# A change to a kernel

A Trainium2 kernel in raw Bass. Each change is traced through the code before it is run; then its result is given, and at the end why.

## The inputs

From the reference program:

~~~python
D_MODEL = 1024
BATCH = 1
SEQ = 256
DEPTH = 1
D_MIX = D_MODEL
GLA_HEADS = 4
GLA_DV = (D_MIX // 2) // GLA_HEADS
GLA_DK = GLA_DV // 2
GLA_LOWRANK = 16
GLA_TAU = 16.0
GLA_CHUNK = 16
ATT_HEADS = 8
ATT_HD = (D_MIX - GLA_HEADS * GLA_DV) // ATT_HEADS
DILATIONS = ((128, 1), (512, 4), (2048, 16))
ATT_BLOCK = 128
N_GROUPS = 4
EXPERTS_PER_GROUP = 8
N_EXPERTS = N_GROUPS * EXPERTS_PER_GROUP
TOP_K = 2
D_FF_EXPERT = 512
MOE_BLOCK = 128
EPS = 1e-6
GLA_QK = GLA_HEADS * GLA_DK
GLA_V = GLA_HEADS * GLA_DV
ATT_W = ATT_HEADS * ATT_HD
IN_SIZES = (GLA_QK, GLA_QK, GLA_V, GLA_V, GLA_LOWRANK, ATT_W, ATT_W, ATT_W)
IN_SPLITS = tuple(sum(IN_SIZES[:i + 1]) for i in range(len(IN_SIZES) - 1))
IN_COLS = sum(IN_SIZES)
CTX_LEN = 256
GRID_W = 64
CHUNK = 64
HG_DK = 128
HG_HEADS = D_MODEL // HG_DK
HG_DV = D_MODEL // HG_HEADS
HG_FDIM = HG_HEADS * HG_DK
HG_VDIM = HG_HEADS * HG_DV
ML_HEADS = 4
ML_DV = D_MODEL // ML_HEADS
ML_DK = ML_DV // 2
ML_QKDIM = ML_HEADS * ML_DK
def setup_inputs(seed=0):
    out = dict(first_inputs(seed))
    for name, value in second_inputs(seed + 1).items():
        if name != "x":
            out[name + "_2"] = value
    return out
def setup_inputs(seed=0):
    import zlib
    import numpy as np
    out = dict(_drawn_inputs(seed))
    spreads = {}
    factors = {'router_group_b': 6.566,
     'router_expert_b': 3.429,
     'ctx_2': 2.771,
     'b_ada_2': 2.693,
     'norm1_g_2': 8.0,
     'norm2_g_2': 11.787,
     'hg_lb_logits_2': 6.852,
     'hg_norm_g_2': 8.0,
     'ml_conv_b_2': 64.0,
     'ml_norm_g_2': 44.694,
     'b_group_2': 20.003,
     'b_router_2': 46.504,
     'final_norm_g_2': 7.995,
     'ml_conv_w_2': 6.702}
    for name, (base, spread) in spreads.items():
        noise = np.random.default_rng([zlib.crc32(name.encode()), seed]).standard_normal(out[name].shape)
        drawn = base * np.exp(spread * noise) if base else spread * noise
        out[name] = jnp.asarray(drawn.astype(out[name].dtype))
    for name, factor in factors.items():
        out[name] = (out[name] * factor).astype(out[name].dtype)
    return out
~~~

## The kernel

This version passes the check below. Parts that the changes do not touch are left out, as marked.

~~~python
from contextlib import ExitStack, contextmanager
import concourse.bass as bass
from concourse import mybir
ALU = mybir.AluOpType
ACT = mybir.ActivationFunctionType
AX_X = mybir.AxisListType.X
F32 = mybir.dt.float32
I32 = mybir.dt.int32
U8 = mybir.dt.uint8
P = 128
D = 1024
T = 256
TT = T // P
KD = D // P
EPS = 1e-6
BANK = 512
LEVELS = (1, 2, 4, 8, 16, 32, 64)
GH, GDK, GDV, GLR = 4, 64, 128, 16
AH, AHD = 8, 64
HH, HDK, HDV = 8, 128, 128
# ... lines 21 to 24 left out
FF = 512
# ... lines 26 to 30 left out
        self.sem, self.n = sem, 0
# ... lines 32 to 38 left out
def phase(nc, tag):
    sems = []
    with ExitStack() as st:
        def sb(name, shape, dt=F32):
            return st.enter_context(nc.sbuf_tensor(tag + name, shape, dt))
        def sem(name):
            sems.append(nc.alloc_semaphore(tag + name))
            return sems[-1]
# ... lines 47 to 49 left out
def setup(nc, stack):
    c = Core()
    c.nc = nc
    def sb(name, shape, dt=F32):
        return stack.enter_context(nc.sbuf_tensor(name, shape, dt))
    c.ring = sb("weight_ring", [P, 6, KD * FF])
    c.h = sb("residual", [P, TT, D])
    c.ident = sb("ident", [P, P])
    c.ones = sb("ones", [P, P])
# ... lines 59 to 61 left out
    c.modc = sb("modulation_columns", [P, 2, 2 * KD])
# ... lines 63 to 68 left out
    c.egain, c.eshift = (sb("expert_" + x, [P, 2, KD]) for x in ("gain", "shift"))
    c.ps = stack.enter_context(nc.psum_tensor("ps", [P, 8, BANK], F32))
    c.vch = Chain(stack.enter_context(nc.semaphore("vector_steps")))
    c.ach = Chain(stack.enter_context(nc.semaphore("scalar_steps")))
    c.pch = Chain(stack.enter_context(nc.semaphore("pool_steps")))
    def arrivals(tag, n):
        return [stack.enter_context(nc.semaphore(f"{tag}{i}")) for i in range(n)]
    c.s_e1, c.s_e2 = arrivals("experts_1_in", 7), arrivals("experts_2_in", 10)
    c.s_m2 = arrivals("mixer_2_in", 4)
    c.s_small = stack.enter_context(nc.semaphore("small_in"))
    c.s_gain = stack.enter_context(nc.semaphore("expert_gain_in"))
# ... lines 80 to 82 left out
    c.S = c.states[:, 0:2 * D].rearrange("p (d n) -> p d n", d=2)
# ... lines 84 to 89 left out
def both_ways(eng, dst, src, sem):
    nonc = dict(allow_slow_non_contiguous=True)
    eng.dma_start(dst[:, 0, :], by_col(src), **nonc).then_inc(sem, 16)
    eng.dma_start(dst[:, 1, :], src.rearrange("o (p k) -> p (o k)", k=KD), **nonc).then_inc(sem, 16)
# ... lines 94 to 112 left out
def piece(c, slot, n=FF, k=KD):
    return c.ring[:, slot, 0:k * n].rearrange("p (k n) -> p k n", k=k)
def load_one(c, sp, sems, u, which, W, e=None, third=None):
    e = bass.ds(u, 1) if e is None else e
    slot = 3 * u + which
# ... lines 118 to 121 left out
    dst = c.ring[:, slot, :] if u < 2 else third[:, which, :]
    sp.dma_start(dst.rearrange("p (o n) -> p o n", o=1), src).then_inc(sems[slot], 16)
def load_cols(c, sp, sems, slot, w, a):
    sp.dma_start(piece(c, slot), w[0, :, a:a + 512].rearrange("(k p) n -> p k n", p=P)).then_inc(sems[slot], 16)
# ... lines 126 to 128 left out
def mixer1(c, t, mod):
# ... lines 130 to 136 stand in the diff
        gcol = sb("gcol", [P, KD])
# ... lines 138 to 154 left out
        AT = sb("AT", [P, GH, 4, P])
        cnt = sb("cnt", [P, TT, T])
        add = sb("add", [P, TT, T])
# ... lines 158 to 163 left out
        catG, catA = nT[:, 0:4], nT[:, 4:8]
        mc = sb("mod_c", [P, KD, 2])
        mcs = sb("mod_silu", [P, KD, 64])
        mpart = sb("mod_part", [P, BANK])
# ... lines 168 to 176 stand in the diff
        Mf = M[:].rearrange("p x c n -> p (x c n)")
        dist, part = Mf[:, 0:T].bitcast(I32), Mf[:, T:2 * T].bitcast(I32)
        junk = Dl[:].rearrange("p x c n -> p (x c n)")
        s_x, s_gain, s_lrw, s_gn = [sem(f"x_in{i}") for i in range(TT)], sem("gain_in"), sem("lowrank_in"), sem("gla_gain_in")
        s_w = [sem(f"w_in{i}") for i in range(6)]
# ... lines 182 to 191 left out
        s_PT, s_PTe, s_pv, s_pvtk = (sem(x) for x in ("PT_done", "PT_ready", "pv_done", "pv_taken"))
# ... lines 193 to 199 stand in the diff
               [("N", 4, 0), ("N", 4, 1), ("N", 5, 0), ("N", 5, 1)]
        NJ = len(jobs)
# ... lines 202 to 208 stand in the diff
            slots.append(slots[read_order[x - 6]])
        for s_, x in zip((3, 4, 0, 1, 2, 5), [WO, WO + 1] + read_order[NX - 6:]):
            label[slots[x]] = s_
        slots = [label[s_] for s_ in slots]
        nth = [slots[:x].count(slots[x]) + 1 for x in range(NX)]
        def has_come(x):
            return s_w[slots[x]], 16 * nth[x]
        def read(x):
            return (s_proj, done_with[x]) if x < 6 else (s_mpart, x - ADA + 1)
        block = st.enter_context(nc.Block())
        @block.sync
        def _(sp):
# ... lines 221 to 223 left out
            def load(x, w, a):
                if x >= 6:
                    sp.wait_ge(*read(read_order[x - 6]))
                sp.dma_start(piece(c, slots[x]), w[0, :, a:a + 512].rearrange("(k p) n -> p k n", p=P)).then_inc(s_w[slots[x]], 16)
# ... lines 228 to 241 left out
        def _(pool):
# ... lines 243 to 247 left out
            pool.dma_start(mc[:, :, 0], t["c_2"].rearrange("o (k p) -> p (o k)", p=P), allow_slow_non_contiguous=True).then_inc(s_mc, 16)
            pool.dma_start(mc[:, :, 1], t["c_ctx_2"].rearrange("(k p) -> p k", p=P), allow_slow_non_contiguous=True).then_inc(s_mc, 16)
            pool.iota(col, [[1, P]], base=0, channel_multiplier=0).then_inc(s_iota, 1)
            pool.iota(row, [[0, P]], base=0, channel_multiplier=1).then_inc(s_iota, 1)
            pool.memset(c.ones[:], 1.0).then_inc(s_iota, 1)
            pool.wait_ge(s_stat, 1)
            pool.wait_ge(s_zero, 1)
            pool.tensor_tensor(stat[:, 1, 0:TT], stat[:, 0, 0:TT], c.neg_half[:, 0:TT], ALU.pow).then_inc(s_rstd, 1)
# ... lines 256 to 262 stand in the diff
            both_ways(pool, c.egain, t["norm2_g"], c.s_gain)
# ... lines 264 to 267 left out
        def _(pe):
            pe.wait_ge(s_ident, 1)
            pe.wait_ge(s_n, 2)
            for b in range(4):
                for q in range(4):
                    k, tt = 2 * b + q // 2, q % 2
                    last = pe.transpose(ps[:, b, q * P:(q + 1) * P], n[:, tt, k * P:(k + 1) * P], c.ident[:])
                last.then_inc(s_tr, 1)
            def project(j, ks=range(KD)):
                kind, x, i = jobs[j]
                bank = 4 + j % 2
                if j >= 2 and ks[0] == 0:
                    pe.wait_ge(s_evac, j - 1)
                if kind in "TN" and i == 0:
                    pe.wait_ge(*has_come(x))
                w = piece(c, slots[x]) if kind in "TN" else None
                if kind == "z":
                    pe.wait_ge(s_evac, LR)
                    pe.wait_ge(s_lrw, 96)
                    last = pe.matmul(ps[:, bank, 0:T], w_gate[:, i * P:(i + 1) * P], lrT[:], start=True, stop=True)
                else:
                    if kind == "lr":
                        pe.wait_ge(s_lrw, 96)
                    for k in ks:
# ... lines 292 to 294 left out
                        if kind == "T":
                            last = pe.matmul(ps[:, bank, 0:T], w[:, k, i * P:(i + 1) * P], nT[:, k, :], start=first, stop=end)
                        elif kind == "N":
                            last = pe.matmul(ps[:, bank, :], nT[:, k, i * P:(i + 1) * P], w[:, k, :], start=first, stop=end)
                        else:
                            j4 = k % 4
                            last = pe.matmul(ps[32 * j4:32 * j4 + 32, bank, 0:T], w_lr[:, k, :], nT[:, k, :], start=(k < 4), stop=(k >= 4))
                if kind == "z" or ks[-1] == KD - 1:
                    last.then_inc(s_proj, 1)
            def scores(it, heads, bank):
                w = (it + 1) * P
                for a in heads:
                    r = slice((a % 2) * 64, (a % 2) * 64 + 64)
                    q = (a - heads[0]) // 2
                    last = pe.matmul(ps[:, bank + a % 2, q * w:(q + 1) * w], aqT[r, a // 2, it * P:(it + 1) * P],
                                     akT[r, a // 2, 0:w], start=True, stop=True)
                last.then_inc(s_S, 1)
            def p_transposes(g):
# ... lines 313 to 318 left out
                for q in range(4):
                    last = pe.transpose(ps[:, g % 4, q * P:(q + 1) * P], src[:, half * 4 + q, jt * P:(jt + 1) * P], c.ident[:])
                last.then_inc(s_PT, 1)
            def weighted_values():
                pe.wait_ge(s_PTe, len(PT_GROUPS))
                pe.wait_ge(s_evac, NJ)
                for hh in range(4):
                    for it in range(TT):
                        for jt in range(it + 1):
                            for par in range(2):
# ... lines 329 to 331 left out
                                last = pe.matmul(ps[par * 64:par * 64 + 64, 4 + hh // 2, at:at + P], av[:, jt, a * AHD:(a + 1) * AHD], p,
                                                 start=(jt == 0), stop=(jt == it))
                    if hh % 2:
                        last.then_inc(s_pv, 1)
            def level(l):
# ... lines 337 to 343 left out
                for hh in range(2):
                    for tile in range(TT if l < NLV else 1):
                        for par in range(2):
# ... lines 347 to 355 left out
                            last = pe.matmul(o, a, b, start=True, stop=True)
                last.then_inc(s_A, 1)
            def mod_piece(i):
                pe.wait_ge(*has_come(ADA + i))
# ... lines 360 to 366 stand in the diff
                    j = k % 4
                    last = pe.matmul(ps[32 * j:32 * j + 32, 7, :], mcs[:, k, 32 - 2 * i:64 - 2 * i], w[:, k, :],
                                     start=(i == 0 and k < 4), stop=(i == NP_ - 1 and k >= 4), skip_group_check=True)
                last.then_inc(s_mpart, 1)
            def mod_total():
                pe.wait_ge(s_mptk, 1)
                for q in range(4):
# ... lines 374 to 381 stand in the diff
            pe.wait_ge(s_evac, 8)
# ... lines 383 to 388 left out
            mod_piece(0)
            for j in range(11, 16):
                project(j)
            mod_piece(1)
# ... lines 393 to 395 left out
            mod_piece(2)
            project(17)
            level(0)
            mod_piece(3)
# ... lines 400 to 425 stand in the diff
                    for jt in range(i2 + 1):
# ... lines 427 to 445 stand in the diff
                    last = pe.transpose(ps[:, 2 + tt, k * P:(k + 1) * P], n[:, tt, k * P:(k + 1) * P], c.ident[:])
                last.then_inc(s_ctr, 1)
            for tt in range(TT):
                pe.wait_ge(s_cT, tt + 1)
                for half in range(2):
                    merge(tt, half, range(4)).then_inc(s_mix, 1)
        @block.scalar
        def _(act):
            link = lambda ins: c.ach(act, ins)
            nonc = dict(allow_slow_non_contiguous=True)
            act.dma_start(gcol[:], t["norm1_g"].rearrange("o (k p) -> p (o k)", p=P), **nonc).then_inc(s_gain, 16)
# ... lines 457 to 464 left out
            act.activation(n[:, 1, :], h[:, 1, :], ACT.Copy, scale=stat[:, 1, 1:2]).then_inc(s_n, 1)
            act.wait_ge(s_gain, 16)
# ... lines 467 to 471 left out
            def take(j):
                kind, x, i = jobs[j]
                bank = 4 + j % 2
# ... lines 475 to 499 left out
            act.activation(mcs[:, :, 32:34], mc[:], ACT.Silu).then_inc(s_mcs, 1)
# ... lines 501 to 512 left out
            for g, (it, jt, half) in enumerate(PT_GROUPS):
# ... lines 514 to 516 left out
                act.activation(dst, ps[:, g % 4, :].rearrange("p (a n) -> p a n", a=4), ACT.Copy).then_inc(s_PTe, 1)
# ... lines 518 to 524 stand in the diff
            level(5)
            take(20)
            level(6)
            for b in range(2):
                act.wait_ge(s_pv, b + 1)
# ... lines 530 to 549 stand in the diff
            dve.memset(w_lr[:], 0.0).then_inc(s_lrz, 1)
# ... lines 551 to 563 left out
            dve.wait_ge(s_gain, 16)
# ... lines 565 to 682 left out
def context(c, t, sb, sem, nT, sq, wide):
    ps = c.ps
# ... lines 685 to 698 left out
    nth, used = {}, {6: 0, 7: 0}
# ... lines 700 to 710 left out
    half = sb("ctx_w", [P, 2, KD * 256])
# ... lines 712 to 738 left out
    s_w, s_row = [sem(f"ctx_w_in{i}") for i in range(2)], [sem(f"ctx_row_in{i}") for i in range(2)]
# ... lines 740 to 772 left out
        for tt in range(TT):
# ... lines 774 to 778 left out
        for tt in range(TT):
# ... lines 780 to 932 left out
        link = lambda ins: c.vch(dve, ins)
# ... lines 934 to 936 left out
        link = lambda ins: c.vch(dve, ins)
# ... lines 938 to 1016 left out
def moe(c, t, w, last):
    nc, ps, h = c.nc, c.ps, c.h
    with phase(nc, w["tag"]) as (st, sb, sem):
# ... lines 1020 to 1023 left out
        mod, ready = w.get("mod"), w.get("ready")
# ... lines 1025 to 1030 left out
        if ready:
            nT, sq = third[:, 1, 0:KD * T].rearrange("p (k n) -> p k n", k=KD), third[:, 0, 0:D]
        else:
            nT = sb("nT", [P, KD, T])
# ... lines 1035 to 1062 left out
        slot = sb("slot", [P, 2, TT])
# ... lines 1064 to 1096 left out
        s_table, s_pad, s_part, s_ptk = sem("block_table"), sem("router_padded"), sem("logit_parts"), sem("parts_taken")
# ... lines 1098 to 1416 left out
        def _(dve):
# ... lines 1418 to 1617 left out
            for tt in range(TT):
                dst = n[:, tt, :]
# ... lines 1620 to 1629 stand in the diff
        NLV = len(LEVELS) + 1
# ... lines 1631 to 1634 left out
        S, C, mctx, lb, oml = c.S, c.C, c.mctx, c.lb, c.oml
        by_k = lambda v: v.rearrange("p (k n) -> p k n", k=KD)
        nT, nTp = by_k(c.three[:, 2, 0:KD * T]), by_k(c.three[:, 2, KD * T:])
        yaT, Vb = by_k(c.three[:, 1, 0:KD * T]), c.three[:, 1, KD * T:]
        Qb = c.three[:, 0, :]
        qT = yaT
        FT = sb("FT", [P, 4128 + 2048])
        misc = sb("misc", [P, 1536])
# ... lines 1643 to 1647 left out
        AT = s5.rearrange("p (a q n) -> p a q n", a=HH, q=4)
# ... lines 1649 to 1660 left out
        LI, LF, az, MM = (FT[0:MH, 4128 + 512 * i:4128 + 512 * i + 512].rearrange("p (d n) -> p d n", d=2) for i in range(4))
        raw = FT[0:16, 4128 + 1536:4128 + 1536 + T]
# ... lines 1663 to 1666 left out
        gate_m = Qb[:, 0:2 * D].rearrange("p (t n) -> p t n", t=TT)
        y_m = Qb[:, 2 * D:4 * D].rearrange("p (t n) -> p t n", t=TT)
# ... lines 1669 to 1674 stand in the diff
        yT = FT[:, 0:2048].rearrange("p (a n) -> p a n", a=KD)
        tmp = FT[:, 2080:2592].rearrange("p (b n) -> p b n", b=2)
        g1, hx = FT[:, 2592:3616], FT[:, 3616:4128]
        RW = 2 * NE
        hT, spare = nT, nTp[:].rearrange("p k n -> p (k n)")
# ... lines 1680 to 1686 left out
        nbT = sb("nbT", [P, 3, HH])
# ... lines 1688 to 1692 left out
        cols = s5[:, 3872:3920].rearrange("p (q t d a) -> p q t d a", q=3, t=TT, d=2)
# ... lines 1694 to 1699 stand in the diff
        s_lbd, s_q, s_qtk, s_p, s_ptk, s_e, s_f, s_kd = (sem(a) for a in (
# ... lines 1701 to 1711 left out
        s_rw, s_rpad, s_shw, s_shp, s_rb, s_rwg = (sem("router_" + a) for a in ("in", "padded", "shift_wide", "shift_done", "bias_in", "scaled"))
# ... lines 1713 to 1718 left out
        def queries_of(l, x, tile):
            L = 2 ** (l - 1)
            at = Qm[:, 0, x, tile * P:(tile + 1) * P]
            runs = [[2 * L, P // (2 * L)], [HH * T + L, 2], [1, L]]
            return bass.AP(at.tensor, at.offset, [list(at.ap[0])] + [r_ for r_ in runs if r_[1] > 1])
        munits = [(d, a) for a in range(MH) for d in range(2)]
        FILL = (3, 3, 3, 3, 3, 3, 3, 3)
# ... lines 1726 to 1736 stand in the diff
                return s_p, 4 * (p - 2) + 4
            if p < 10:
                return s_t, 2 * (p - 6) + 2
            if p < 12:
                return s_x, 4 * (p - 10) + 4
            if p < 16:
                return s_v, 2 * (p - 12) + 2
            if p < 22:
                return s_fl, 4 * (p - 16) + 4
            return s_B, 4 * (p - 22) + 4
# ... lines 1747 to 1754 stand in the diff
            load_one(c, sp, c.s_e2, 2, 0, W, third=c.three)
# ... lines 1756 to 1768 left out
        def _(pool):
            link = lambda ins: c.pch(pool, ins)
            b = t["b_in_2"]
            def bias_row(q):
                a = M2_PIECES[(6, 7, 8, 9, 12, 13, 14, 15)[q]][1]
                pool.dma_start(bv[:, q % 2, :], row_view(b, a, a + 512)).then_inc(s_bv[q % 2], 16)
            pool.tensor_scalar(mcol[:, 1, :], c.modc[:, 0, KD:2 * KD], 1.0, None, ALU.add).then_inc(s_gm, 1)
# ... lines 1776 to 1781 stand in the diff
            link(pool.memset(tri[:], 1.0))
# ... lines 1783 to 1787 left out
            pool.wait_ge(s_nTd, 4)
# ... lines 1789 to 1795 stand in the diff
            pool.wait_ge(s_iM, 4)
# ... lines 1797 to 1802 left out
            pool.tensor_tensor(stat[:, 1, :], stat[:, 0, :], c.neg_half[:], ALU.pow).then_inc(s_yr, 1)
# ... lines 1804 to 1810 stand in the diff
                bias_row(q)
# ... lines 1812 to 1818 left out
            pool.tensor_tensor(halves, c.ident[:, 0:RW], c.ident[:, RW:P], ALU.add).then_inc(s_rpad, 1)
            pool.wait_ge(c.s_gain, 3 * GAIN)
# ... lines 1821 to 1826 stand in the diff
            pool.tensor_tensor(c.egain[:], c.egain[:], escale, ALU.mult).then_inc(s_eg, 1)
# ... lines 1828 to 1838 left out
        def _(pe):
# ... lines 1840 to 1853 left out
            def forget(j):
                w = arrived(pe, 2 + j // 4) if j % 4 == 0 else piece(c, slot_of(2 + j // 4))
                if j < 4:
                    pe.wait_ge(s_qtk, j + 1)
                else:
                    pe.wait_ge(s_ptk, j - 3)
                for k in range(KD):
                    mm = pe.matmul(ps[:, 4 + j % 4, 0:T], w[:, k, (j % 4) * P:(j % 4 + 1) * P], nT[:, k, :], start=(k == 0), stop=(k == KD - 1))
                mm.then_inc(s_p, 1)
# ... lines 1863 to 1870 stand in the diff
                    mm = pe.matmul(ps[:, 6 + j % 2, :], nT[:, k, tile * P:(tile + 1) * P], w[:, k, :], start=(k == 0), stop=(k == KD - 1))
                mm.then_inc(s_t, 1)
            def unit(m):
# ... lines 1874 to 1876 left out
                else:
                    pe.wait_ge(s_M, 2 * (l - 1) + hg + 1)
                    if l < NLV:
                        pe.wait_ge(s_km, 12 + 4 * hg if l == 1 else 2 * HH + 2 * (l - 2) + hg + 1)
                if m >= 3:
                    pe.wait_ge(s_Atk, m - 2)
                for q in range(4):
                    x = hg * 4 + q
                    for tile in range(TT):
# ... lines 1886 to 1889 left out
                        elif l < NLV:
                            a, b = (K1 if l == 1 else Km)[:, x, this], queries_of(l, x, tile)
                        else:
# ... lines 1893 to 1902 stand in the diff
                if 0 < s_ < NU // 2 - 1:
                    tokens(s_)
            def qk(j):
                w = arrived(pe, 10 + j // 4) if j % 4 == 0 else piece(c, slot_of(10 + j // 4))
# ... lines 1907 to 1939 left out
            def values(j):
                i, tile = 12 + j // 2, j % 2
                w = arrived(pe, i) if tile == 0 else piece(c, slot_of(i))
                if j >= 4:
                    pe.wait_ge(s_vtk, j - 3)
                elif j == 1:
                    pe.wait_ge(s_xtk, 8)
                for k in range(KD):
                    mm = pe.matmul(ps[:, j % 4, :], nTp[:, k, tile * P:(tile + 1) * P], w[:, k, :], start=(k == 0), stop=(k == KD - 1))
                mm.then_inc(s_v, 1)
# ... lines 1950 to 1957 left out
            for j in range(2, 6):
                values(j)
            pe.wait_ge(s_ex, 3)
            pe.wait_ge(s_ya, 4)
            for q, src in enumerate((LI, az, LF)):
                for tile in range(TT):
                    for d in range(2):
# ... lines 1965 to 1970 stand in the diff
                if a:
# ... lines 1972 to 1980 left out
            def filler(f):
                i, j = divmod(f, 4)
                w = arrived(pe, 16 + i) if j == 0 else piece(c, slot_of(16 + i))
                if f >= 2:
                    pe.wait_ge(s_flt, f - 1)
                rhs = nT if i < 4 else yaT
# ... lines 1987 to 1989 left out
            pe.wait_ge(s_qk, 1)
# ... lines 1991 to 1996 stand in the diff
                if m + 1 < len(munits):
# ... lines 1998 to 2080 left out
        def _(act):
            act.activation(n[:, 1, :], h[:, 1, :], ACT.Copy, scale=c.hsq[:, 1:2]).then_inc(s_n1, 1)
            act.wait_ge(s_gm, 2)
            for b in (0, 2):
                act.wait_ge(s_tr, b + 1)
                for k in (2 * b, 2 * b + 1):
                    act.activation(nT[:, k, :], ps[:, b, (k % 2) * T:(k % 2 + 1) * T], ACT.Identity,
                                   scale=mcol[:, 0, k:k + 1], bias=c.modc[:, 0, k:k + 1]).then_inc(s_nTa, 1)
            act.wait_ge(s_n, 1)
            act.wait_ge(s_r1, 1)
# ... lines 2091 to 2096 stand in the diff
                act.activation(K1[:, a, d::2], K[:, d, a, d::2], ACT.Copy).then_inc(s_km, 1)
            for j in range(8):
                act.wait_ge(s_q, j + 1)
                act.activation(qT[:, j, :], ps[:, (j + 4) % 8, 0:T], ACT.Silu, bias=bT[:, 0, j:j + 1]).then_inc(s_qtk, 1)
            for j in range(2 * HH):
                d, a = divmod(j, HH)
# ... lines 2103 to 2105 left out
                act.activation(K[:, d, a, :], z, ACT.Sigmoid, scale=-1.0, bias=nbT[:, 1 + d, a:a + 1]).then_inc(s_ptk, 1)
                if j >= 2:
# ... lines 2108 to 2113 stand in the diff
                    act.wait_ge(s_kr, 2 * (l - 2) + hg + 1)
                    hs = slice(hg * 4, hg * 4 + 4)
                    halves = lambda v: v.rearrange("p c (b s e) -> p (c b) s e", s=2, e=2 ** (l - 1))
                    for d in range(2):
                        ins = act.activation(halves(Km[:, hs, :])[:, :, d, :], halves(K[:, d, hs, :])[:, :, d, :], ACT.Copy)
# ... lines 2119 to 2121 left out
            act.activation(gate, gate_in, ACT.Silu).then_inc(s_silu, 1)
# ... lines 2123 to 2131 left out
            act.activation(LI, ps[0:MH, 0, :].rearrange("p (d n) -> p d n", d=2), ACT.Copy).then_inc(s_rows, 1)
            act.activation(LF, ps[0:MH, 4, :].rearrange("p (d n) -> p d n", d=2), ACT.Copy).then_inc(s_rows, 1)
# ... lines 2134 to 2144 left out
            for b in range(4):
                act.wait_ge(s_ytr, b + 1)
# ... lines 2147 to 2152 stand in the diff
                d, a = munits[m]
# ... lines 2154 to 2167 left out
            for m, (d, a) in enumerate(munits):
                for tile in range(TT):
# ... lines 2170 to 2173 left out
                    act.activation(r[:, e % 2, :], ps[:, 5 + 2 * (e % 2), 0:VW], ACT.Copy, scale=cols[:, 1, tile, d, a:a + 1]).then_inc(s_r, 1)
# ... lines 2175 to 2182 left out
            for b in (0, 2):
                act.wait_ge(s_ymt, b + 1)
                for x in range(2):
                    act.activation(ybT[:, 2 * b + x, :].rearrange("p (r q) -> p q r", r=ROWS),
                                   ps[:, 4 + b, x * T:(x + 1) * T].rearrange("p (q r) -> p q r", r=ROWS), ACT.Copy).then_inc(s_yb, 1)
# ... lines 2188 to 2195 left out
            for g in range(3):
                half, tile = divmod(g, 2)
                act.wait_ge(s_hT, g + 1)
                act.activation(hT[:, 4 * half:4 * half + 4, tile * P:(tile + 1) * P], ps[:, g, :].rearrange("p (k n) -> p k n", k=4),
                               ACT.Copy).then_inc(s_hca, 1)
# ... lines 2201 to 2203 left out
        def _(dve):
# ... lines 2205 to 2213 left out
            def forget(j):
                d, a = divmod(j, HH)
                dve.wait_ge(s_e, j + 1)
                dve.wait_ge(s_ptk, j + 1)
# ... lines 2218 to 2266 left out
            def tokens(j):
# ... lines 2268 to 2274 left out
                if tile == 1:
                    dve.wait_ge(s_ttk, j + 1)
                    dve.tensor_copy(mark[:], c.ones[:, 0:1]).then_inc(s_bvu, 1)
            def gather_A(m):
                l, hg = hunits[m]
                dve.wait_ge(s_A, m + 1)
                for tile in range(TT):
                    src = ps[:, 2 * (m % 3) + tile, :].rearrange("p (a n) -> p a n", a=4)
                    mask = c.mask_d[:] if l == DIAG else c.mask_x[:, min(l, NLV - 1) - 1, :]
                    if l == NLV:
                        ins = dve.tensor_copy(AT[:, heads(hg), 1 + tile, :], src)
# ... lines 2286 to 2299 stand in the diff
            scale(2)
# ... lines 2301 to 2334 left out
            one = c.ones[0:MH, 0:1].to_broadcast([MH, T])
# ... lines 2336 to 2340 left out
            for d in range(2):
                u = rev(LI[:, d, :], d)
# ... lines 2343 to 2348 stand in the diff
                    yv = y[:, tile, hg * 512:hg * 512 + 512]
# ... lines 2350 to 2366 left out
            def values(j):
                q, tile = j // 2, j % 2
                if tile == 0:
                    dve.wait_ge(s_bv[q % 2], 16 * (2 + q // 2) + 16)
                dve.wait_ge(s_v, j + 1)
                if j < 4:
                    dst = Vm[:, tile, 2 * q:2 * q + 2, 0:MDV]
                    dve.tensor_tensor(dst, ps[:, j % 4, :].rearrange("p (a n) -> p a n", a=2),
                                      bv[:, q % 2, :].rearrange("p (a n) -> p a n", a=2), ALU.add).then_inc(s_vtk, 1)
                else:
                    dst = gate_m[:, tile, (q - 2) * 512:(q - 2) * 512 + 512]
                    dve.tensor_tensor(dst, ps[:, j % 4, :], bv[:, q % 2, :], ALU.add).then_inc(s_vtk, 1)
                if tile == 1 and q < 2:
# ... lines 2380 to 2391 stand in the diff
            dve.wait_ge(s_ctk, 1)
            values(6)
            values(7)
# ... lines 2395 to 2454 left out
            dve.wait_ge(s_flt, NF)
# ... lines 2456 to 2461 stand in the diff
                link(dve.tensor_tensor(tmp[:, j % 2, :], pre[:, 1, j, :], ps[:, j % 4, 0:T], ALU.mult))
# ... lines 2463 to 2487 left out
def two_blocks(nc, t, mod):
    with ExitStack() as stack:
        c = setup(nc, stack)
        mixer1(c, t, mod)
        with ExitStack() as st:
# ... lines 2493 to 2495 left out
            c.three = st.enter_context(nc.sbuf_tensor("expert_set_2", [P, 3, KD * FF], F32))
            mixer2(c, t, mod)
            moe(c, t, dict(EXPERTS_2, sets=3, gains=3 * GAIN, mod=mod[0:1, :], sems=c.s_e2, late=(), ready=1), True)
# ... lines 2499 to 2504 left out
def kernel(**inputs):
# ... lines 2506 to 2516 left out
    mod = nc.dram_tensor("modulation_rows", (2, 6 * 1024), _mybir.dt.from_np(_np.dtype("float32"))).ap()
# ... lines 2518 to 2520 left out
~~~

## The check

Each version is built for the chip and then run in the instruction-level simulator with its race detector on. The run must end, and the outputs must be finite and agree with the reference within bounds. A version can fail by a data race, a semaphore race, a deadlock, NaN or inf, wrong values, a read of memory that it has not written, or a refusal by the build. The simulator fills memory that was never written with NaN and refuses most reads of bytes that still belong to an earlier tile.

## Change 1, to the kernel above

~~~diff
--- before.py
+++ after.py
@@ -130,7 +130,7 @@
     nc, ps, h = c.nc, c.ps, c.h
     with phase(nc, "m1_") as (st, sb, sem):
         NLV = len(LEVELS) + 1
-        NP_ = 6 * D // BANK
+        NP_ = 2 * D // BANK
         n = sb("n", [P, TT, D])
         nT = sb("nT", [P, KD, T])
         sq = sb("sq", [P, D])
@@ -168,9 +168,7 @@
         pick = sb("mod_pick", [P, 32])
         brow = sb("mod_bias_rows", [2 * KD, P])
         each = sb("mod_each", [2 * KD, 4, 4, 2])
-        brow2 = sb("mod_later_bias", [KD, BANK])
         mask_f = sb("mask_f", [P, 7, P], U8)
-        mrow = sb("mod_rows", [KD, BANK])
         flat = lambda x: x[:].rearrange("p a n -> p (a n)")
         col, row, xor = (flat(az)[:, i * P:(i + 1) * P].bitcast(I32) for i in range(3))
         gt, high = (flat(zT)[:, i * P:(i + 1) * P].bitcast(I32) for i in range(2))
@@ -193,7 +191,6 @@
         s_cat, s_ctr, s_cT, s_mix = (sem(x) for x in ("cat_ready", "cat_transposed", "catT_ready", "mix_done"))
         s_mc, s_mz, s_mcs, s_pick, s_mb = (sem("mod_" + x) for x in ("c_in", "zeroed", "silu", "pick", "bias_in"))
         s_mpart, s_mptk, s_msum, s_modc = (sem("mod_" + x) for x in ("part", "part_taken", "sum", "cols"))
-        s_mout = sem("mod_out")
         w_cols = [1552, 2064, 0, 1024, 512, 2576]
         jobs = [("T", 0, i) for i in range(4)] + [("T", 1, i) for i in range(4)] + [("T", 2, i) for i in range(4)] + \
                [("lr", None, 0), ("N", 3, 0), ("z", None, 0), ("z", None, 1), ("N", 3, 1)] + \
@@ -202,7 +199,7 @@
         LR, Z1 = 13, 16
         done_with = [max(j + 1 for j, job in enumerate(jobs) if job[1] == x) for x in range(6)]
         ADA, WO, NX = 6, 6 + NP_, 8 + NP_
-        read_order = [0, 1, ADA, 2, ADA + 1, 3, ADA + 2, ADA + 3, 4, ADA + 4, ADA + 5, 5] + [ADA + i for i in range(6, NP_)]
+        read_order = [0, 1, ADA, 2, ADA + 1, 3, ADA + 2, ADA + 3, 4, 5]
         label = {}
         slots = list(range(6))
         for x in range(6, NX):
@@ -256,7 +253,6 @@
             for tt in range(TT):
                 pool.iota((dist, part)[tt], [[-1, T]], base=tt * P, channel_multiplier=1).then_inc(s_dist, 1)
             pool.dma_start(brow[:], t["b_ada_2"][:, 0:2 * D].rearrange("o (k p) -> (o k) p", p=P)).then_inc(s_mb, 16)
-            pool.dma_start(brow2[:], t["b_ada_2"][:, 2 * D:6 * D].rearrange("o (i n) -> (o i) n", n=BANK)).then_inc(s_mb, 16)
             pool.dma_start(gn[:], row_view(t["gla_norm_g"], 0, GDV)).then_inc(s_gn, 16)
             pool.memset(AT[:], 0.0).then_inc(s_AT0, 1)
             pool.wait_ge(s_proj, 9)
@@ -360,7 +356,7 @@
                 if i == 0:
                     pe.wait_ge(s_mcs, 1)
                     pe.wait_ge(s_pick, 1)
-                    pe.wait_ge(s_mb, 32)
+                    pe.wait_ge(s_mb, 16)
                     pe.matmul(ps[:, 6, 0:4 * KD], brow[:], each[:].rearrange("k q i r -> k (q i r)"), start=True, stop=False, skip_group_check=True)
                 w = piece(c, slots[ADA + i])
                 for k in range(KD):
@@ -374,8 +370,11 @@
                     last = pe.matmul(ps[:, 6, q * KD:(q + 1) * KD], mpart[:, q * P:(q + 1) * P], pick[:, 0:KD],
                                      start=False, stop=(q == 3), skip_group_check=True)
                 last.then_inc(s_msum, 1)
-                pe.matmul(ps[0:KD, 7, :], pick[:, KD:3 * KD:2], mpart[:], start=True, stop=False)
-                pe.matmul(ps[0:KD, 7, :], c.ident[0:KD, 0:KD], brow2[:], start=False, stop=True).then_inc(s_msum, 1)
+            def merge(tt, half, ks):
+                for k in ks:
+                    last = pe.matmul(ps[:, 4 + 2 * half + tt, :], nT[:, k, tt * P:(tt + 1) * P], piece(c, slots[WO + half])[:, k, :],
+                                     start=(k == 4), stop=(k == 3))
+                return last
             early, late = range(0, 4), range(4, KD)
             for j in range(9):
                 project(j)
@@ -400,26 +399,26 @@
             project(18, early)
             level(1)
             project(18, late)
-            mod_piece(4)
             level(2)
+            mod_total()
             project(19)
             level(3)
-            mod_piece(5)
             project(20, early)
             level(4)
             project(20, late)
-            mod_piece(6)
             level(5)
             weighted_values()
-            mod_piece(7)
             level(6)
-            mod_piece(8)
-            mod_piece(9)
+            for half in range(2):
+                pe.wait_ge(*has_come(WO + half))
+            pe.wait_ge(s_pvtk, 2)
+            merge(0, 0, range(4, 8))
             level(7)
-            mod_piece(10)
-            mod_piece(11)
+            merge(1, 0, range(4, 8))
             level(8)
-            mod_total()
+            pe.wait_ge(s_modc, 1)
+            merge(0, 1, range(4, 8))
+            merge(1, 1, range(4, 8))
             pe.wait_ge(s_Atk, NLV + 1)
             for i2 in range(TT):
                 for hd in range(GH):
@@ -427,19 +426,6 @@
                         last = pe.matmul(ps[:, i2, hd * P:(hd + 1) * P], AT[:, hd, jt * 2 + i2, :],
                                          gv[:, jt, hd * P:(hd + 1) * P], start=(jt == 0), stop=(jt == i2))
                 last.then_inc(s_og, 1)
-            def merge(tt, half, ks):
-                for k in ks:
-                    last = pe.matmul(ps[:, 4 + 2 * half + tt, :], nT[:, k, tt * P:(tt + 1) * P], piece(c, slots[WO + half])[:, k, :],
-                                     start=(k == 4), stop=(k == 3))
-                return last
-            for half in range(2):
-                pe.wait_ge(*has_come(WO + half))
-            pe.wait_ge(s_pvtk, 2)
-            merge(0, 0, range(4, 8))
-            merge(1, 0, range(4, 8))
-            pe.wait_ge(s_modc, 2)
-            merge(0, 1, range(4, 8))
-            merge(1, 1, range(4, 8))
             for tt in range(TT):
                 pe.wait_ge(s_cat, tt + 1)
                 for k in range(4):
@@ -518,7 +504,14 @@
             take(17)
             level(1)
             level(2)
+            act.wait_ge(s_mpart, NP_)
+            act.activation(mpart[:], ps[:, 7, :], ACT.Copy).then_inc(s_mptk, 1)
             take(18)
+            act.wait_ge(s_msum, 1)
+            for r in range(2):
+                ins = act.activation(c.modc[:, r, :].rearrange("p (i q) -> p q i", q=4),
+                                     ps[:, 6, 0:4 * KD].rearrange("p (q i r) -> p q i r", q=4, r=2)[:, :, :, r], ACT.Copy)
+            ins.then_inc(s_modc, 1)
             level(3)
             take(19)
             level(4)
@@ -530,20 +523,9 @@
                 act.activation(catA[:, 2 * b:2 * b + 2, :].rearrange("p k n -> p (k n)"), ps[:, 4 + b, :], ACT.Copy).then_inc(s_pvtk, 1)
             level(7)
             level(8)
-            act.wait_ge(s_mpart, NP_)
-            act.activation(mpart[:], ps[:, 7, :], ACT.Copy).then_inc(s_mptk, 1)
-            act.wait_ge(s_msum, 2)
-            for r in range(2):
-                ins = act.activation(c.modc[:, r, :].rearrange("p (i q) -> p q i", q=4),
-                                     ps[:, 6, 0:4 * KD].rearrange("p (q i r) -> p q i r", q=4, r=2)[:, :, :, r], ACT.Copy)
-            ins.then_inc(s_modc, 1)
-            act.activation(mrow[:], ps[0:KD, 7, :], ACT.Copy).then_inc(s_modc, 1)
-            act.wait_ge(s_modc, 2)
-            act.dma_start(mod[0:1, 2 * D:6 * D].rearrange("o (i n) -> (o i) n", n=BANK), mrow[:]).then_inc(s_mout, 16)
             for tt in range(TT):
                 act.wait_ge(s_ctr, tt + 1)
                 act.activation(catG[:, :, tt * P:(tt + 1) * P], ps[:, 2 + tt, :].rearrange("p (k n) -> p k n", k=4), ACT.Copy).then_inc(s_cT, 1)
-            act.wait_ge(s_mout, 16)
         @block.vector
         def _(dve):
             link = lambda ins: c.vch(dve, ins)
@@ -1620,10 +1602,18 @@
                 dve.scalar_tensor_tensor(by_m(dst), acc(tt, 0, 4), stat[:, 1, tt:tt + 1], by_m(frow[:]), ALU.mult, ALU.mult).then_inc(s_end, 1)
 def m2_load(c, sp, t, p):
     name, a = M2_PIECES[p]
-    load_cols(c, sp, c.s_m2, p % 4, t[name], a)
+    load_cols(c, sp, c.s_m2, M2_AT[p] % 4, t[name], a)
 M2_PIECES = [("w_in_2", a) for a in (O_HQ, O_HQ + 512, O_HF, O_HF + 512, O_HF + 1024, O_HF + 1536, O_HV, O_HV + 512, O_HG, O_HG + 512,
                                      O_MQ, O_MQ + 512, O_MV, O_MV + 512, O_MG, O_MG + 512, O_P11, O_P12, O_P11 + 512, O_P12 + 512)] + \
-            [(w, a) for w in ("w_branch_a_2", "w_branch_b_2", "w_out_2") for a in (0, 512)]
+            [(w, a) for w in ("w_branch_a_2", "w_branch_b_2", "w_out_2") for a in (0, 512)] + \
+            [("w_ada_2", a) for a in (3 * D, 3 * D + 512, 4 * D, 4 * D + 512, 2 * D, 2 * D + 512, 5 * D, 5 * D + 512)]
+ADA2 = 26
+M2_SLOTS = ((0, ADA2, ADA2 + 2, ADA2 + 3, ADA2 + 4, ADA2 + 5, ADA2 + 6, ADA2 + 7, 24), (1, ADA2 + 1, 6, 9, 12, 15, 18, 21, 25),
+            (2, 4, 7, 10, 13, 16, 19, 22), (3, 5, 8, 11, 14, 17, 20, 23))
+M2_AT = {p: 4 * turn + slot for slot, ps in enumerate(M2_SLOTS) for turn, p in enumerate(ps)}
+M2_BEFORE = {p: ps[turn] for ps in M2_SLOTS for turn, p in enumerate(ps[1:])}
+M2_ISSUE = (ADA2, ADA2 + 1, ADA2 + 2, 4, ADA2 + 3, 5, 6, 7, ADA2 + 4, 8, 9, 10, 11, 12, 13, 14, ADA2 + 5, 15, ADA2 + 6, 16, ADA2 + 7, 17,
+            18, 24, 19, 20, 21, 22, 23, 25)
 def mixer2(c, t, mod):
     nc, ps, h = c.nc, c.ps, c.h
     with phase(nc, "m2_") as (st, sb, sem):
@@ -1669,6 +1659,10 @@
         sel = misc[0:MH, D:D + 512].rearrange("p (a n) -> p a n", a=MH)
         grow_m = misc[:, 0:D]
         den = sb("den_", [P, 1])
+        cvec, csilu = c.modc[:, 1, 0:KD], c.modc[:, 1, KD:2 * KD]
+        ada_sum = [AT[:, 2 * i:2 * i + 2, 1:3, :].rearrange("p a q n -> p a (q n)") for i in range(4)] + \
+                  [y_m[:, i // 2, (i % 2) * 512:(i % 2) * 512 + 512].rearrange("p (a n) -> p a n", a=2) for i in range(4)]
+        ada_rows = (misc[:, D:D + 512], FT[:, 0:512])
         pre = s4.rearrange("p (x a n) -> p x a n", x=2, a=KD)
         A = S[:].rearrange("p d n -> p (d n)").rearrange("p (a n) -> p a n", a=KD)
         ybT = Vb.rearrange("p (a n) -> p a n", a=KD)
@@ -1694,6 +1688,8 @@
         s_w = c.s_m2
         s_bv, s_bvu, s_hrow, s_grow, s_g1 = [sem(f"bv_in{i}") for i in range(2)], sem("bv_used"), sem("hrow_in"), sem("grow_in"), sem("g1_in")
         s_es, s_eg = sem("expert_scale_in"), sem("expert_gain")
+        s_ada, s_cin, s_cs, s_az2, s_ab, s_as, s_atk, s_arow = (sem("ada_" + a) for a in (
+            "summed", "c_in", "silu", "zeroed", "bias_in", "total", "total_taken", "rows_out"))
         s_r1 = sem("first_root")
         s_gm, s_n, s_n1, s_hsc, s_tr, s_nTa, s_nTd, s_nTp = (sem(a) for a in (
             "gain", "normed0", "normed1", "h_scaled", "n_tr", "nT_even", "nT_odd", "nT_permuted"))
@@ -1726,11 +1722,13 @@
         first_fill = [sum(FILL[:i]) for i in range(9)]
         NF = 24
         def slot_of(p):
-            return p % 4
+            return M2_AT[p] % 4
         def arrived(pe, p):
-            pe.wait_ge(s_w[slot_of(p)], 16 * (p // 4) + 16)
+            pe.wait_ge(s_w[slot_of(p)], 16 * (M2_AT[p] // 4) + 16)
             return piece(c, slot_of(p))
         def used(p):
+            if p >= ADA2:
+                return s_ada, p - ADA2 + 1
             if p < 2:
                 return s_q, 4 * p + 4
             if p < 6:
@@ -1747,8 +1745,8 @@
         block = st.enter_context(nc.Block())
         @block.sync
         def _(sp):
-            for p in range(4, len(M2_PIECES)):
-                sp.wait_ge(*used(p - 4))
+            for p in M2_ISSUE:
+                sp.wait_ge(*used(M2_BEFORE[p]))
                 m2_load(c, sp, t, p)
             W = [t[x] for x in ("w_gate_2", "w_up_2", "w_down_2")]
             sp.wait_ge(s_ymt, 4)
@@ -1776,6 +1774,11 @@
             pool.wait_ge(s_gm, 1)
             pool.tensor_tensor(mcol[:, 0, :], mcol[:, 0, :], mcol[:, 1, :], ALU.mult).then_inc(s_gm, 1)
             pool.tensor_tensor(c.rowb[:, 0:TT], c.rowb[:, 0:TT], c.neg_half[:, 0:TT], ALU.pow).then_inc(s_r1, 1)
+            pool.dma_start(cvec, t["c_2"].rearrange("o (k p) -> p (o k)", p=P), allow_slow_non_contiguous=True).then_inc(s_cin, 16)
+            pool.memset(AT[:, :, 1:3, :], 0.0).then_inc(s_az2, 1)
+            pool.wait_ge(s_az2, 1)
+            pool.dma_start(AT[0:1, :, 1:3, :].rearrange("p a q n -> p a (q n)"),
+                           t["b_ada_2"][:, 3 * D:5 * D].rearrange("o (a n) -> o a n", a=HH)).then_inc(s_ab, 16)
             pool.dma_start(hrow, row_view(t["hg_norm_g_2"], 0, D)).then_inc(s_hrow, 16)
             bias_row(0)
             bias_row(1)
@@ -1789,7 +1792,6 @@
             pool.tensor_copy(nTp[:].rearrange("p k (q r) -> p k q r", r=ROWS),
                              nT[:].rearrange("p k (r q) -> p k q r", r=ROWS)).then_inc(s_nTp, 1)
             both_ways(pool, c.egain, t["norm2_g_2"], c.s_gain)
-            both_ways(pool, c.eshift, mod[0:1, 3 * D:4 * D], c.s_gain)
             for q in range(2, 4):
                 pool.wait_ge(s_bvu, q - 1)
                 bias_row(q)
@@ -1804,7 +1806,13 @@
             pool.wait_ge(s_y, 2)
             pool.dma_start(grow_m, row_view(t["ml_norm_g_2"], 0, D)).then_inc(s_grow, 16)
             pool.wait_ge(s_o, 4)
+            pool.memset(Qb[:, 2 * D:4 * D], 0.0).then_inc(s_az2, 1)
+            pool.wait_ge(s_az2, 2)
+            for i, a in enumerate((2 * D, 5 * D)):
+                pool.dma_start(y_m[0:1, i, :], t["b_ada_2"][:, a:a + D]).then_inc(s_ab, 16)
             pool.memset(Vm[:, :, :, MDV:VW], 1.0).then_inc(s_tri, 1)
+            pool.wait_ge(s_arow, 16)
+            both_ways(pool, c.eshift, mod[0:1, 3 * D:4 * D], c.s_gain)
             both_ways(pool, escale, mod[0:1, 4 * D:5 * D], s_es)
             for q in range(6, 8):
                 pool.wait_ge(s_bvu, q - 1)
@@ -1821,6 +1829,7 @@
             pool.tensor_copy(shw, c.eshift[:, 0, :][:, :, None].to_broadcast([P, KD, P])).then_inc(s_shw, 1)
             pool.wait_ge(s_yms, 1)
             pool.tensor_tensor(mstat[:, 1, :], mstat[:, 0, :], c.neg_half[:, 0:8], ALU.pow).then_inc(s_ymr, 1)
+            pool.wait_ge(s_arow, 48)
             pool.dma_start(g1, row_view(mod, 2 * D, 3 * D)).then_inc(s_g1, 16)
             pool.wait_ge(s_es, GAIN)
             link(pool.tensor_scalar(escale, escale, 1.0, None, ALU.add))
@@ -1863,8 +1872,10 @@
             def tokens(j):
                 i, tile = 6 + j // 2, j % 2
                 w = arrived(pe, i) if tile == 0 else piece(c, slot_of(i))
-                if j < 2:
-                    pe.wait_ge(s_ptk, 15 + j)
+                if j == 0:
+                    pe.wait_ge(s_ptk, 15)
+                elif j == 1:
+                    pe.wait_ge(s_atk, 1)
                 else:
                     pe.wait_ge(s_ttk, j - 1)
                 for k in range(KD):
@@ -1893,10 +1904,18 @@
                             a, b = K[:, tile, x, this], Q[tile][:, x, other]
                         mm = pe.matmul(o, a, b, start=True, stop=True)
                 mm.then_inc(s_A, 1)
+            def ada_total(b, bank):
+                pe.wait_ge(s_ada, 4 * b + 4)
+                for i in range(4):
+                    mm = pe.matmul(ps[32 * i:32 * i + 32, bank, :].rearrange("p (a n) -> p a n", a=2), c.ones[:, 0:32], ada_sum[4 * b + i],
+                                   start=True, stop=True)
+                mm.then_inc(s_as, 1)
             for j in range(2 * HH):
                 forget(j)
             pe.wait_ge(s_qtk, 8)
             tokens(0)
+            pe.wait_ge(s_ptk, 16)
+            ada_total(0, 7)
             for s_ in range(NU // 2):
                 unit(2 * s_)
                 unit(2 * s_ + 1)
@@ -1965,6 +1984,7 @@
                         at = ((q * TT + tile) * 2 + d) * MH
                         mm = pe.matmul(ps[:, 4, at:at + MH], src[:, d, tile * P:(tile + 1) * P], c.ident[0:MH, 0:MH], start=True, stop=True)
             mm.then_inc(s_cols, 1)
+            ada_total(1, 5)
             values(6)
             values(7)
             def keys_queries(a):
@@ -1991,6 +2011,7 @@
             pe.wait_ge(s_vtk, 8)
             pe.wait_ge(s_ctk, 1)
             pe.wait_ge(s_tri, 3)
+            pe.wait_ge(s_atk, 2)
             keys_queries(0)
             max_row(0)
             for m, (d, a) in enumerate(munits):
@@ -2091,6 +2112,12 @@
             for tt in range(TT):
                 act.activation(h[:, tt, :], h[:, tt, :], ACT.Copy, scale=c.rowb[:, tt:tt + 1]).then_inc(s_hsc, 1)
             act.wait_ge(s_lbd, 1)
+            act.wait_ge(s_cin, 16)
+            act.activation(csilu, cvec, ACT.Silu).then_inc(s_cs, 1)
+            def take_ada(b, bank):
+                act.wait_ge(s_as, b + 1)
+                act.activation(ada_rows[b], ps[:, bank, :], ACT.Copy).then_inc(s_atk, 1)
+                act.wait_ge(s_atk, b + 1)
             def first_keys(j):
                 d, a = divmod(j, HH)
                 act.wait_ge(s_f, 2 * j + 2)
@@ -2108,6 +2135,8 @@
                     first_keys(j - 2)
             first_keys(2 * HH - 2)
             first_keys(2 * HH - 1)
+            take_ada(0, 7)
+            act.dma_start(mod[0:1, 3 * D:5 * D].rearrange("o (i n) -> (o i) n", n=512), ada_rows[0][0:P:32, :]).then_inc(s_arow, 16)
             act.wait_ge(s_A, 4)
             for l in range(2, NLV):
                 for hg in range(2):
@@ -2147,6 +2176,10 @@
                 act.activation(yaT[:, 2 * b:2 * b + 2, :].rearrange("p k n -> p (k n)"), ps[:, 4 + b, :], ACT.Copy).then_inc(s_ya, 1)
             act.wait_ge(s_cv, 8)
             act.activation(QK, QK, ACT.Silu).then_inc(s_qk, 1)
+            take_ada(1, 5)
+            for i, a in enumerate((2 * D, 5 * D)):
+                act.dma_start(mod[0:1, a:a + D].rearrange("o (i n) -> (o i) n", n=512),
+                              ada_rows[1][64 * i:64 * i + 64:32, :]).then_inc(s_arow, 16)
             act.wait_ge(s_vtk, 8)
             act.activation(gate_m, gate_m, ACT.Sigmoid).then_inc(s_gate, 1)
             def exps(m):
@@ -2286,14 +2319,33 @@
                     else:
                         ins = dve.copy_predicated(AT[:, heads(hg), 3 * tile, :], mask[:, None, :].to_broadcast([P, 4, P]), src)
                 ins.then_inc(s_Atk, 1)
+            def ada(i, ks=range(KD)):
+                w = arrived(dve, ADA2 + i)
+                if ks[0] == 0:
+                    dve.wait_ge(s_cs, 1)
+                    dve.wait_ge(s_ab, 16 if i < 4 else 48)
+                for k in ks:
+                    ins = dve.scalar_tensor_tensor(ada_sum[i], w[:, k, :].rearrange("p (a n) -> p a n", a=2), csilu[:, k:k + 1], ada_sum[i],
+                                                   ALU.mult, ALU.add)
+                    if k < KD - 1:
+                        link(ins)
+                if ks[-1] == KD - 1:
+                    ins.then_inc(s_ada, 1)
+            ADA_AT = {1: (1, range(0, 3)), 2: (1, range(3, 6)), 3: (1, range(6, 8)), 4: (2, range(0, 3)), 5: (2, range(3, 6)), 6: (2, range(6, 8)),
+                      9: (3, range(0, 3)), 10: (3, range(3, 6)), 11: (3, range(6, 8))}
+            ada(0)
             for j in range(HH):
                 forget(j)
+                if j in ADA_AT:
+                    ada(*ADA_AT[j])
             dve.wait_ge(s_qtk, 8)
             dve.wait_ge(s_f, 2 * HH)
             dve.wait_ge(s_tr, 4)
             first(0)
             for j in range(HH, 2 * HH):
                 forget(j)
+                if j in ADA_AT:
+                    ada(*ADA_AT[j])
             dve.wait_ge(s_f, 4 * HH)
             first(1)
             gather_A(0)
@@ -2343,6 +2395,7 @@
                 link(dve.tensor_tensor_scan(rev(MM[:, d, :], d), u, u, mctx[:, d, :], ALU.max, ALU.max))
             link(dve.tensor_tensor(LF, MM, LF, ALU.add))
             dve.tensor_scalar(LF, LF, -1.0, 80.0, ALU.mult, ALU.min).then_inc(s_max, 1)
+            dve.wait_ge(s_arow, 16)
             for hg in range(2):
                 for tile in range(TT):
                     dve.wait_ge(s_o, 2 * hg + tile + 1)
@@ -2380,12 +2433,18 @@
                     dve.wait_ge(s_vtk, j + 1)
                     dve.tensor_copy(mark[:], c.ones[:, 0:1]).then_inc(s_bvu, 1)
             dve.wait_ge(s_o, 4)
+            ada(4)
             values(0)
+            ada(5)
             values(1)
             for j in range(4, 8):
                 conv(j)
-            for j in range(2, 6):
-                values(j)
+            values(2)
+            ada(6)
+            values(3)
+            values(4)
+            ada(7)
+            values(5)
             dve.wait_ge(s_cols, 1)
             link(dve.tensor_copy(s5[:, 3872:3920], ps[:, 4, 0:48]))
             dve.tensor_scalar(cols[:, 1], cols[:, 1], SC, None, ALU.mult).then_inc(s_ctk, 1)
@@ -2456,6 +2515,7 @@
             link(dve.tensor_tensor(A[:, 0:4], A[:, 0:4], pre[:, 0, 0:4], ALU.mult))
             link(dve.tensor_tensor(A[:, 4:8], A[:, 4:8], pre[:, 0, 4:8], ALU.mult))
             dve.wait_ge(s_sg, 2)
+            dve.wait_ge(s_arow, 48)
             dve.wait_ge(s_num, 2 * len(munits))
             for j in range(8):
                 dve.wait_ge(s_B, j + 1)
~~~

### Trace

1. Hunks in order.
 - Mixer 1: `NP_` goes from 12 to 4. `brow2`, `mrow` and `s_mout` go. `read_order` shrinks to ten entries. The `s_mb` wait drops from 32 to 16. The row total in bank 7 goes. `mod_total` moves after `level(2)`, and `merge` moves in among levels 6 to 8. The ACT evacuations of banks 7 and 6 move to match, and the store to `mod` goes.
 - Mixer 2: eight `w_ada_2` pieces (26 to 33) join a new slot table. New views are `cvec`, `csilu`, `ada_sum` and `ada_rows`, with eight semaphores. Pool adds zero fills, bias DMAs and a later `c.eshift` load. PE adds `ada_total` in banks 7 and 5, ACT adds `take_ada` and three stores, and DVE adds `ada(i)`.

2. Mixer 1 slots. `ADA, WO, NX` = 6, 10, 12. `read_order` = [0,1,6,2,7,3,8,9,4,5]. Appending gives slots[6..11] = 0,1,0,2,1,3. The label loop zips (3,4,0,1,2,5) with [10,11,8,9,4,5], whose slots are 1,3,0,2,4,5: six distinct keys. WO keeps ring slots 3 and 4. Load 8 waits `s_mpart` 1, load 10 waits `s_mpart` 2 and load 11 waits `s_proj` 18; all are reached before the PE needs those pieces. The numbering closes.

3. Does the early `mod_total` deadlock? PE runs `mod_piece(3)`, `project(18)`, `level(2)`, then waits `s_mptk` 1. ACT after `level(2)` waits `s_mpart` 4, already issued, copies bank 7, runs `take(18)`, then waits `s_msum` 1, which needs only `s_mptk`. `project(19)` waits `s_evac` 18, which `take(17)` supplies. There is no cycle.

4. Banks of the earlier `merge`. Half 0 writes banks 4 and 5 after `pe.wait_ge(s_pvtk, 2)`, so ACT has read both. Half 1 writes 6 and 7 after `s_modc` 1, raised by the last copy from bank 6, which follows the copy from bank 7 on ACT's FIFO. PE issues `level(6)` before the `s_pvtk` wait, so ACT can reach its catA copies. The groups stay open over levels 7 and 8, while later outputs use banks 0 to 3. The level banks are left out.

5. Bias counts. One DMA remains on `s_mb`, so 16 is the full count. `each` is [2*KD,4,4,2], four pieces per row, which is 2*D/512. `mcs[:, k, 32 - 2*i:64 - 2*i]` places piece i's two rows at 2i. Closed.

6. Mixer 2 slot table. `M2_AT` keeps 0 to 3 at turn 0. Slot 0 runs 0,26,28,29,30,31,32,33,24; slot 1 runs 1,27,6,9,12,15,18,21,25; slots 2 and 3 end in 22 and 23. The last occupants were 24,25,22,23 under `p % 4` as well, so later expert loads meet the same occupants. Piece 24 arrives at 16*8+16 = 144, the ninth load on its semaphore.

7. SP issue order against DVE progress. 26 waits `s_q` 4 and 27 waits `s_q` 8. 28 waits `s_ada` 1, given by `ada(0)` before any `forget`. 4 waits `s_p` 4, and 29 waits `s_ada` 3, given at `forget` j=6. 5 waits `s_p` 8 and feeds PE `forget(12)`, so DVE's j=6 does not depend on it. 30 waits `s_ada` 4 at j=11, whose PE work needs only piece 4. Later, 31 waits `s_ada` 5 after 14 has been issued; `ada(4)` needs `s_o` 4 and piece 30. 32 waits `s_ada` 6 after 15 (`s_v` 2); 33 waits `s_ada` 7 after 16 (`s_v` 4); PE `values(3)` has no take to wait for. 17 needs `s_v` 6: `values(5)` needs `s_vtk` 2. 24 waits `s_ada` 8. No cycle appears.

8. Sums. Bias for 3D to 5D goes to partition 0 of `AT[:, :, 1:3, :]`, eight runs of 256; `ada_sum[i]` takes two runs, 512 columns, matching pieces 3D, 3D+512, 4D, 4D+512. The second set maps 2D and 5D to `y_m` rows 0 and 1. The zero fill is waited through `s_az2` before the bias DMA; DVE waits `s_ab` 16, then 48. The ones matmul adds partition 0's bias once. `scalar_tensor_tensor` reads two SBUF tensors starting at partition 0, the same quadrant, and each k is linked. Values agree.

9. Bank 7 in `ada_total(0, 7)`: `pe.wait_ge(s_ptk, 16)` frees `forget(15)`'s bank, and `tokens(1)` now waits `s_atk` 1. Each matmul writes one 32-partition quadrant with K=128, so zero regions stay apart; the Trainium skill's PSUM page makes groups in different quadrants of one bank independent. Bank 5: PE passed `s_ya` 4, so the transposes there are read, and `s_atk` 2 precedes `keys_queries(0)`. Values 6 and 7 use banks 2 and 3.

10. Overwrites of the sums. `gather_A` writes AT indices 1 and 2 only for l == NLV, after an `s_A` that follows `ada_total(0)` on PE; the Trainium skill says matmuls complete in program order. `y_m` is zeroed after `s_o` 4, and later writers follow PE work behind `s_atk` 2.

11. Does `s_arow` 16 admit increments of the later stores? Those stores follow `s_as` 2, hence `s_ada` 8, hence DVE `ada(4)`, which stands after `dve.wait_ge(s_arow, 16)`. The first store is complete by then, so the Trainium skill's warning about two DMAs sharing a semaphore does not bite. `eshift` and `escale` read `mod` after 16, `g1` after 48. `s_ab` likewise: the second pair follows `s_o` 4, after `ada(0..3)`.

12. Aliases. `ada_rows[0]` is `misc[:, D:D+512]`, which covers `sel`; `ada_rows[1]` is `FT[:, 0:512]`, under `yT`, and DVE waits 48 before the final sums. The writers of `sel` and the homes of `n`, `QK` and `s5` are left out, so an early `sel` cannot be settled. `c.modc[:, 1]` is the context row; printed mixer 2 reads only row 0.

13. The stores read partitions 0, 32, 64, 96 by stepping dim 0, where the Trainium skill says the DMA takes its partition. Tiles shrink in mixer 1 and none is added in mixer 2.

14. Every printed wait closes. The riskiest new access is the ACT write and store of `ada_rows[0]` over `sel`; the printed line nearest to closing it is `dve.wait_ge(s_arow, 16)`, with the builder of `sel` unseen. The forecast is a pass, with that alias as the main doubt.

Verdict before the run: it passes the check (chance of passing: 66 in 100).

### Result

The version passed the check. It also gave the right result on a Trainium2 chip.

## Why change 1 passed

A near version failed with a data race:

~~~text
RaceCondition: Single-core race (core 0)
WRITE(m2_FT) without proper synchronization with prior op READ(m2_FT) that updates m2_ada_rows_out to 32, but this WRITE only waited on m2_ada_rows_out >= 16 since its last clear or decrement (3 increments before that are not counted). The prior op is SDMA packets on HWDGE queue of Activation (qActDynamicHW) engines 0,1 (#8 on engine 0).
[cut]
~~~

From that version to this one:

~~~diff
--- before.py
+++ after.py
@@ -2516,4 +2516,5 @@
             link(dve.tensor_tensor(A[:, 4:8], A[:, 4:8], pre[:, 0, 4:8], ALU.mult))
             dve.wait_ge(s_sg, 2)
+            dve.wait_ge(s_arow, 48)
             dve.wait_ge(s_num, 2 * len(munits))
             for j in range(8):
~~~

The most fragile place is the reuse of `FT[:, 0:512]`. In `ada_rows` that slice holds the second pair of summed rows, and ACT stores it to `mod` with two DMAs, each ending in `.then_inc(s_arow, 16)`. `yT = FT[:, 0:2048]` covers the same bytes. The DVE tail therefore needs both reads finished before anything writes there again.

The line that ensures this is `dve.wait_ge(s_arow, 48)`, placed before the loop over `s_B`. Three stores add 16 each: 16, 32, 48. The earlier `dve.wait_ge(s_arow, 16)` covers only the store of `ada_rows[0]`.

The near version differs by that one line alone. Its message names a READ of `m2_FT` by a store that raises `m2_ada_rows_out` to 32, and a WRITE of `m2_FT` that had waited only for 16. The read is the first of the two `ada_rows[1]` stores, taking two partitions on engines 0 and 1. The writer is likely the DVE filling `yT`, but that line is left out.

The rule comes from the message and the DMA page: a DMA's reads of SBUF are known to be over when its full semaphore increment has arrived. The `tmp` writes in the printed loop start at column 2080 and do not touch the slice.

The trace in hindsight. Step 12 decided it: "DVE waits 48 before the final sums", with the overlap under `yT` named.

Step 2, "load 11 waits `s_proj` 18": `read_order[5]` is 3, and ("N", 3, 1) is job index 16, so `done_with[3]` is 17.

Step 8, "each k is linked": `if k < KD - 1` links k = 0 to 6; k = 7 raises `s_ada`.

Step 12, "printed mixer 2 reads only row 0": `cvec` and `csilu` lie in `c.modc[:, 1]`, and the new ACT and DVE code reads them.

Step 14 put the greatest risk on `ada_rows[0]` over `sel`; the near run shows it at `ada_rows[1]`.

Steps 4 and 12 rested on left-out lines. The pass settles, in the simulator, the level banks and the `sel` alias.

To carry over. When a change parks data in a reused SBUF slice and stores it by DMA, check that the slice's next writer waits for the total count of every store that reads it, not for an earlier store on the same semaphore.
